# A change to a kernel

A Trainium2 kernel in raw Bass. Each change is traced through the code before it is run; then its result is given, and at the end why.

## The inputs

From the reference program:

~~~python
D_MODEL = 1024
BATCH = 1
SEQ = 256
DEPTH = 2
N_A = (DEPTH + 1) // 2
N_B = DEPTH // 2
D_RNN = D_MODEL
N_RNN_BLOCKS = 8
RNN_BLOCK = D_RNN // N_RNN_BLOCKS
CONV_WIDTH = 4
LRU_C = 8.0
N_HEADS = 16
N_KV_HEADS = 4
HEAD_DIM = 64
GROUP = N_HEADS // N_KV_HEADS
Q_DIM = N_HEADS * HEAD_DIM
KV_DIM = N_KV_HEADS * HEAD_DIM
WINDOW = 128
ATTN_BLOCK = 128
ROPE_THETA = 500000.0
ROT_DIM = HEAD_DIM // 4
D_FF = 3584
N_EXPERTS = 8
TOP_K = 2
EPS = 1e-6
NEG_INF = -1e30
kernel_name = "hybrid_rglru_swa_sink_moe_trunk"
_drawn_inputs = setup_inputs
def setup_inputs(seed: int = 0) -> dict:
    key = jax.random.key(seed)
    ks = jax.random.split(key, 32)
    u = jax.random.uniform(ks[9], (N_A, D_RNN), jnp.float32, 0.9, 0.999)
    s = u ** (1.0 / LRU_C)
    return {
        "x": _normal(ks[0], (BATCH, SEQ, D_MODEL), 1.0),
        "positions": jnp.broadcast_to(jnp.arange(SEQ, dtype=jnp.int32), (BATCH, SEQ)),
        "norm_mix": 1.0 + _normal(ks[1], (DEPTH, D_MODEL), 0.02),
        "norm_ffn": 1.0 + _normal(ks[2], (DEPTH, D_MODEL), 0.02),
        "norm_final": 1.0 + _normal(ks[3], (D_MODEL,), 0.02),
        "lru_w_in": _normal(ks[4], (N_A, D_MODEL, 2 * D_RNN), D_MODEL ** -0.5),
        "lru_conv_w": _normal(ks[5], (N_A, CONV_WIDTH, D_RNN), CONV_WIDTH ** -0.5),
        "lru_conv_b": _normal(ks[6], (N_A, D_RNN), 0.02),
        "lru_w_a": _normal(ks[7], (N_A, N_RNN_BLOCKS, RNN_BLOCK, RNN_BLOCK), RNN_BLOCK ** -0.5),
        "lru_b_a": _normal(ks[8], (N_A, D_RNN), 0.02),
        "lru_w_x": _normal(ks[10], (N_A, N_RNN_BLOCKS, RNN_BLOCK, RNN_BLOCK), RNN_BLOCK ** -0.5),
        "lru_b_x": _normal(ks[11], (N_A, D_RNN), 0.02),
        "lru_lambda": jnp.log(s) - jnp.log1p(-s),
        "lru_w_out": _normal(ks[12], (N_A, D_RNN, D_MODEL), D_RNN ** -0.5),
        "attn_w_qkv": _normal(ks[13], (N_B, D_MODEL, Q_DIM + 2 * KV_DIM), D_MODEL ** -0.5),
        "attn_b_qkv": _normal(ks[14], (N_B, Q_DIM + 2 * KV_DIM), 0.02),
        "attn_sinks": _normal(ks[15], (N_B, N_HEADS), 1.0),
        "attn_w_o": _normal(ks[16], (N_B, Q_DIM, D_MODEL), Q_DIM ** -0.5),
        "attn_b_o": _normal(ks[17], (N_B, D_MODEL), 0.02),
        "ffn_w_gate": _normal(ks[18], (N_A, D_MODEL, D_FF), D_MODEL ** -0.5),
        "ffn_w_up": _normal(ks[19], (N_A, D_MODEL, D_FF), D_MODEL ** -0.5),
        "ffn_w_down": _normal(ks[20], (N_A, D_FF, D_MODEL), D_FF ** -0.5),
        "moe_w_router": _normal(ks[21], (N_B, D_MODEL, N_EXPERTS), D_MODEL ** -0.5),
        "moe_w_gate": _normal(ks[22], (N_B, N_EXPERTS, D_MODEL, D_FF), D_MODEL ** -0.5),
        "moe_w_up": _normal(ks[23], (N_B, N_EXPERTS, D_MODEL, D_FF), D_MODEL ** -0.5),
        "moe_w_down": _normal(ks[24], (N_B, N_EXPERTS, D_FF, D_MODEL), D_FF ** -0.5),
    }
def setup_inputs(seed=0):
    import zlib
    import numpy as np
    out = dict(_drawn_inputs(seed))
    spreads = {}
    factors = {'norm_final': 2.996, 'lru_b_a': 8.0, 'lru_b_x': 7.332, 'attn_sinks': 3.223}
    for name, (base, spread) in spreads.items():
        noise = np.random.default_rng([zlib.crc32(name.encode()), seed]).standard_normal(out[name].shape)
        drawn = base * np.exp(spread * noise) if base else spread * noise
        out[name] = __import__('jax').numpy.asarray(drawn.astype(out[name].dtype))
    for name, factor in factors.items():
        out[name] = (out[name] * factor).astype(out[name].dtype)
    return out
~~~

## The kernel

This version passes the check below. Parts that the changes do not touch are left out, as marked.

~~~python
from contextlib import ExitStack
import numpy as np
import concourse.bass as bass
from concourse import mybir
P = 128
D = 1024
KC = D // P
T = 256
TT = T // P
F = 3584
E = 8
TOPK = 2
# ... lines 13 to 24 left out
SLOT = 2048
PARTS = 3
# ... lines 27 to 49 left out
ROWS = {}
# ... lines 51 to 88 left out
def trunk(nc, x, positions, params, lru_gates, lru_w_in, lru_w_out, attn_w_qkv, attn_b_qkv, attn_sinks, attn_w_o,
          ffn_w_gate, ffn_w_up, ffn_w_down, moe_w_gate, moe_w_up, moe_w_down, norm_final, consts, out):
    with ExitStack() as ctx:
        def sb(name, shape, dt=F32):
            return ctx.enter_context(nc.sbuf_tensor(name, shape, dt))
        def sem(name):
            return ctx.enter_context(nc.semaphore(name))
# ... lines 96 to 103 left out
        w_hi, w_lo = sb("w_hi", [P, PARTS, SLOT], F32R), sb("w_lo", [P, PARTS, SLOT], F32R)
# ... lines 105 to 112 left out
        mask_mem = sb("mask_mem", [P, 4 * P], BF16)
        xg_hi, xg_lo = sb("xg_hi", [P, KC, CAP], F32R), sb("xg_lo", [P, KC, CAP], F32R)
        ht_hi, ht_lo = sb("ht_hi", [P, 2, 2, CAP], F32R), sb("ht_lo", [P, 2, 2, CAP], F32R)
        cst = sb("cst", [P, NCONST])
        par = sb("par", [P, NPAR])
        small = sb("small", [P, 256])
        table = sb("table", [1, 2 + MAX_OVER], I32)
        ps = ctx.enter_context(nc.psum_tensor("ps", [P, 8, 512], F32))
        rows_in = nc.dram_tensor("rows_in", [E * CAP, D], F32).ap()
        rows_out = nc.dram_tensor("rows_out", [(E - 1) * CAP, D], F32).ap()
        def const(name, rows=P):
            a, n = CONSTS[name]
            return cst[0:rows, a:a + n]
        def param(name, c=0):
            a, _ = ROWS[name]
            return par[:, a + c:a + c + 1]
        wr = par[:, NROWS:NPAR].rearrange("p (k e) -> p k e", e=E)
        scr = ring[:, DENSE:DENSE + 4, :].rearrange("p s n -> p (s n)")
        xc = scr[:, 0:2048].rearrange("p (c t) -> p c t", c=KC)
        rr = scr[:, 2048:4096].rearrange("p (c t) -> p c t", c=KC)
        aa = scr[:, 4096:6144].rearrange("p (c t) -> p c t", c=KC)
        yy = scr[:, 6144:8192].rearrange("p (c t) -> p c t", c=KC)
        half = ROT // 2
        pos_i = scr[:, 2304:2304 + TT].bitcast(I32)
        pos_f = scr[:, 2320:2320 + TT]
        ang, turns, ang2, turns2 = (scr[:, 2560 + 32 * m:2560 + 32 * m + TT * half] for m in range(4))
        xpad = work[:, 0:4 * 260].rearrange("p (b t) -> p b t", b=4)
        asq = work[:, 1024:1024 + 4 * T].rearrange("p (c t) -> p c t", c=4)
        ix = hn[:, :, :]
        u_raw = ring[:, SLOTS - 1, :].rearrange("p (c t) -> p c t", c=KC)
# ... lines 143 to 148 stand in the diff
        k_tok = scr[:, 2560:3072].rearrange("p (b h d) -> p b h d", b=TT, h=NKV)
        v_tok = scr[:, 3072:3584].rearrange("p (b h d) -> p b h d", b=TT, h=NKV)
        kd = hn[:, :, :].rearrange("p (g m) t -> p g m t", m=2)
        q_fm = scr[:, 4608:5632].rearrange("p (n c t) -> p n c t", n=2, c=2)
        probs = scr[:, 5632:7168].rearrange("p (m n) -> p m n", m=3)
        sinks, negs = scr[:, 7168:7184], scr[:, 7184:7200]
        stat = scr[:, 7200:7328]
        rope_cos, rope_sin = (scr[:, 7328 + 128 * m:7456 + 128 * m].rearrange("p (b h m i) -> p b h m i", b=TT, h=GROUP, m=2)
                              for m in range(2))
        rms2, rstd2 = scr[:, 7584:7586], scr[:, 7586:7588]
        probs_t = ring[:, SLOTS - 1, 0:3 * 512].rearrange("p (m n) -> p m n", m=3)
        heads_tok = work[:, 0:1024].rearrange("p (n b d) -> p n b d", n=2, b=TT)
        k_twice = work[:, 1024:2048].rearrange("p (b h n) -> p b h n", b=TT, h=NKV)
        sq_all = hn[:, :, :]
        heads_hi, heads_lo = u_hi, u_lo
        mask_bf = mask_mem[:, 0:3 * P]
        ident_bf = mask_mem[:, 3 * P:4 * P]
        ffn_gu = work[:, :].rearrange("p (b f m t) -> p b f m t", b=2, f=2, m=2)
        hn_tok = work[:, :].rearrange("p (b d) -> p b d", b=TT)
        sel = sel_mem[:, 0:2 * CAP].rearrange("p (b n) -> p b n", b=TT)
        selw = sel_mem[:, 2 * CAP:4 * CAP].rearrange("p (b n) -> p b n", b=TT)
        gt = gt_mem[0:CAP, :]
        hn_flat = hn[:, :, :].rearrange("p c t -> p (c t)")
        h_tok = hn_flat[0:CAP, 0:2 * CHF].rearrange("p (b f) -> p b f", b=2)
        y_tok = hn_flat[0:CAP, 1024:2048]
        h_rows = h[:, :, :].rearrange("p c t -> p (c t)").rearrange("p (b d) -> p b d", b=TT)
        final_row = [xg_mem[:, 0:512], hn_flat[:, 512:1024]]
        x_rows = row_mem[0:CAP, :]
# ... lines 177 to 198 left out
        cmp_a, cmp_b = (sel_mem[:, 128 * m:128 * m + 128] for m in range(2))
        by_pair = [a.rearrange("p (b e j) -> p b e j", b=TT, e=E) for a in (cmp_a, cmp_b)]
        by_block = [a.rearrange("p (b n) -> p b n", b=TT) for a in (cmp_a, cmp_b)]
        earlier_twice = const("earlier").unsqueeze(1).to_broadcast([P, TT, E * E])
        rt = hn_flat[:, KC * CAP:1024]
        flags, incl, excl = (rt[:, NFLAG * m:NFLAG * (m + 1)] for m in range(3))
        over_e, base, tabf = flags[:, 0:MAX_OVER], flags[:, MAX_OVER:2 * MAX_OVER], excl[0:1, 0:2 + MAX_OVER]
        hit = rt[:, 3 * NFLAG:(3 + MAX_OVER) * NFLAG].rearrange("p (o f) -> p o f", o=MAX_OVER)
        hit2_flat = rt[:, (3 + MAX_OVER) * NFLAG:(3 + 2 * MAX_OVER) * NFLAG]
        hit2 = hit2_flat.rearrange("p (o f) -> p o f", o=MAX_OVER)
        prod = hit2_flat[:, 0:MAX_OVER * E].rearrange("p (o e) -> p o e", o=MAX_OVER)
        onehot_at = (3 + 2 * MAX_OVER) * NFLAG
        onehot = rt[:, onehot_at:onehot_at + MAX_OVER * E].rearrange("p (o e) -> p o e", o=MAX_OVER)
        rank1 = rank[:, :, 1:1 + E]
        loaded = [sem(f"loaded{s}") for s in range(SLOTS)]
        x_in, par_in, cst_in, pos_in = [sem("x_in_low"), sem("x_in_high")], sem("par_in"), sem("cst_in"), sem("pos_in")
        out_sem = sem("out_sem")
        dve_chain, act_chain = sem("dve_chain"), sem("act_chain")
        h_ready = sem("h_ready")
        rms_ready, mean_ready = sem("rms_ready"), sem("mean_ready")
        ix_done, scanned, u_hi_ready = sem("ix_done"), sem("scanned"), sem("u_hi_ready")
        hn_ready, late_sq, mean_sq, token_root, rstd_seen = (
            sem(n) for n in ("hn_ready", "late_squares", "mean_squares", "token_root", "token_rstd_ready"))
        u_raw_ready, projected, x0_low = sem("u_raw_ready"), sem("lru_projected"), sem("first_half_loaded")
        x_scaled, tap_done, conv_done = sem("x_scaled"), sem("first_tap_done"), sem("conv_done")
        gates_ready, gates_evac = sem("gates_ready"), sem("gates_evac")
        bias_half, lam_exp, neg_ready, decay_ready, tanh_ready, var_ready, root_ready = (
            sem(n) for n in ("bias_half", "lam_exp", "neg_ready", "decay_ready", "tanh_ready", "var_ready", "root_ready"))
# ... lines 227 to 232 stand in the diff
        sq_total, att_sum, att_rms, att_u_hi, att_u = (sem(n) for n in ("sq_total", "att_sum", "att_rms", "att_u_hi", "att_u"))
        bias_in, mask_ready, qkv_evac, tok_ready = (sem(n) for n in ("att_bias_in", "mask_ready", "qkv_evac", "tok_ready"))
        kd_half = sem("kd_half_done")
        t_ready, t_act, t_dve = sem("turned"), sem("turned_evac_by_act"), sem("turned_evac_by_dve")
        scores, negmax, exp_done, sink_arg = (sem(n) for n in ("scores", "negmax", "exp_done", "sink_arg"))
        heads_ps, heads_normed, heads_cast = sem("heads_ps"), sem("heads_normed"), sem("heads_cast")
        logits_ready, gap_ready, gap_exp, sel_ready, pos_ready, counted, table_ready = (
            sem(n) for n in ("logits_ready", "gap_ready", "gap_exp", "sel_ready", "pos_ready", "counted", "table_ready"))
        hn_turned, hn_tok_ready = sem("hn_turned"), sem("hn_tok_ready")
        onehot_ready, weighted_ready, gathered, xg_ready = (
            sem(n) for n in ("onehot_ready", "weighted_ready", "gathered", "xg_ready"))
        hi_done, lo_done, parts_used = sem("hi_done"), sem("lo_done"), sem("parts_used")
        m_silu, m_h, h_turned, ht_hi_ready, ht_ready, xg_hi_ready, y_staged = (
            sem(n) for n in ("moe_silu_done", "moe_h_done", "h_turned", "ht_hi_ready", "ht_ready", "xg_hi_ready", "y_staged"))
        g_turned, g_ready = sem("g_turned"), sem("g_ready")
        rows_blank, rows_normed, places_ready, dispatched, rows_back, rows_stored = (
            sem(n) for n in ("rows_blank", "rows_normed", "places_ready", "dispatched", "rows_back", "rows_stored"))
        sums_blank, firsts_in, seconds_in, half_sums, combined = (
            sem(n) for n in ("sums_blank", "firsts_in", "seconds_in", "half_sums", "combined"))
        h_turned_back, row_scattered, row_added = (sem(n) for n in ("h_turned_back", "row_scattered", "row_added"))
        final_in, row_squared, row_summed, row_rooted, row_rstd, row_weighted = (
            sem(n) for n in ("final_in", "row_squared", "row_summed", "row_rooted", "row_rstd", "row_weighted"))
        y_low_done, y_low_staged, y_high_staged = sem("y_low_done"), sem("y_low_staged"), sem("y_high_staged")
        out_by_act, out_by_dve = sem("out_by_act"), sem("out_by_dve")
        slot_of = [k % DENSE for k in range(DENSE_LOADS)]
        total = {s: 0 for s in range(SLOTS)}
        arrive = []
        for k, s in enumerate(slot_of):
# ... lines 261 to 293 left out
        TURN_AT = {(what, g): n for n, (what, g, _) in enumerate(TURNS)}
        TURN_BANK = {(what, g): 5 + n % 3 for n, (what, g, _) in enumerate(TURNS)}
        def emptied(what, g):
            n = TURN_AT[what, g]
            engine = TURNS[n][2]
            return (t_act if engine == "act" else t_dve), sum(e == engine for _, _, e in TURNS[:n + 1])
# ... lines 300 to 302 left out
        MEAN_AT = (7, 3)
        LOGIT_BANK, MEAN_BANK, RANK_BANK, TURN_BACK = 0, 2, 3, (5, 6, 7, 1)
        WO_BANK = (1, 2, 3, 4)
        block = ctx.enter_context(nc.Block())
        @block.sync
        def _(sp):
# ... lines 309 to 345 left out
            def load(i, e, at, places, first=False):
                for n, (what, c, ahead) in enumerate(places, at):
# ... lines 348 to 360 left out
            NEXT_BODY = [(what, c, 1) for what, c, _ in BODY]
# ... lines 362 to 373 left out
            for n, (b, m, _) in enumerate(QUARTERS):
# ... lines 375 to 379 left out
        def _(act):
# ... lines 381 to 428 left out
            nc.scalar.activation(rstd, ps[:, MEAN_AT[0], 0:T], ACT.Sqrt, bias=eps_col, scale=1.0 / D).then_inc(rms_ready, 1)
# ... lines 430 to 472 left out
            nc.scalar.activation(rstd, ps[:, MEAN_AT[1], 0:T], ACT.Sqrt, bias=eps_col, scale=1.0 / D).then_inc(rms_ready, 1)
# ... lines 474 to 545 left out
            def keep_tokens(g):
                act.wait_ge(hn_turned, g + 1)
                m, b = g // TT, g % TT
                nc.scalar.copy(hn_tok[:, b, 512 * m:512 * m + 512], ps[:, TURN_BACK[g], :]).then_inc(hn_tok_ready, 1)
# ... lines 550 to 552 left out
            nc.scalar.activation(mean_root, ps[:, MEAN_BANK, 0:TT], ACT.Sqrt, bias=eps_col, scale=1.0 / D).then_inc(token_root, 1)
# ... lines 554 to 563 left out
            def stage_xg(i):
                for g in range(2):
                    act.wait_ge(gathered, 2 * i + (g + 1))
                    nc.scalar.copy(xg_hi[:, 4 * g:4 * g + 4], ps[:, 4 + g, 0:4 * CAP].rearrange("p (c n) -> p c n", c=4)).then_inc(xg_hi_ready, 1)
# ... lines 568 to 646 left out
            def final_rows(q):
                nc.scalar.activation(row_root, eps_col.to_broadcast([P, TT]), ACT.Sqrt)
                for n, (b, m, _) in enumerate(QUARTERS):
# ... lines 650 to 653 left out
                act.wait_ge(row_rstd, q + 1)
                for m in range(2):
                    act.wait_ge(row_weighted, 2 * q + (m + 1))
                    rows = out_tok[:, 0, 512 * m:512 * m + 512]
                    nc.scalar.activation(rows, rows, ACT.Copy, scale=row_mean[:, 0:1]).then_inc(out_by_act, 1)
            first_lead()
            body(0, None, first=True, fetch=True)
            for i in range(E - 1):
                cross(i)
                body(i + 1, BODY_AT - 1, fetch=(i + 2 < E))
            for m in range(2):
                act.dma_start(final_row[m], norm_final.rearrange("(a d) -> a d", a=1)[:, 512 * m:512 * m + 512].to_broadcast([P, 512])).then_inc(final_in, 16)
            finish(E - 1, first=True)
            final_rows(0)
            act.wait_ge(table_ready, 1)
            n_over = act.value_load(table[0:1, 0:1], min_val=0, max_val=MAX_OVER)
            with act.Fori(0, MAX_OVER) as o:
                with act.If(o < n_over):
                    stage_xg(o + E)
                    lead(o + E)
                    body(o + E, None)
                    finish(o + E)
                    final_rows(o + 1)
        @block.vector
        def _(dve):
            links = [0]
            def link(ins):
                links[0] += 1
# ... lines 682 to 687 stand in the diff
            V.memset(small[:, 96:160], 0.0).then_inc(zero_ready, 1)
            link(V.memset(lt[:, 47:48], EPS))
            dve.wait_ge(par_in, 16)
            a, n = ROWS["lam"]
            lam = par[:, a:a + n]
            link(V.tensor_scalar(lt[:, 16:24], lam, -1.0, None, ALU.mult))
            V.tensor_tensor(lt[:, 0:8], lam, lt[:, 16:24], ALU.max).then_inc(lam_exp, 1)
            a, n = ROWS["b_a"]
            V.tensor_scalar(half_b, par[:, a:a + 2 * n], 0.5, None, ALU.mult).then_inc(bias_half, 1)
            def angles():
                dve.wait_ge(cst_in, 16)
                dve.wait_ge(pos_in, 16)
                link(V.tensor_copy(pos_f, pos_i))
                for b in range(TT):
                    link(V.tensor_scalar(ang[:, b * half:(b + 1) * half], const("inv_freq"), pos_f[:, b:b + 1], None, ALU.mult))
                V.tensor_copy(mask_bf, const("mask")).then_inc(mask_ready, 1)
                V.tensor_copy(ident_bf, const("ident")).then_inc(mask_ready, 1)
                magic = 1.5 * 2.0 ** 23
                rest, parts = 2 * np.pi, []
                for _ in range(3):
                    unit = 2.0 ** (np.floor(np.log2(rest)) - 7)
                    parts.append(float(np.floor(rest / unit) * unit))
                    rest -= parts[-1]
                parts.append(float(rest))
                link(V.tensor_scalar(turns, ang, 1.0 / (2 * np.pi), None, ALU.mult))
                link(V.tensor_scalar(turns2, turns, 0.25, magic, ALU.add, ALU.add))
                link(V.tensor_scalar(turns, turns, magic, None, ALU.add))
                link(V.tensor_scalar(turns2, turns2, -magic, None, ALU.add))
# ... lines 716 to 725 left out
            def split_dense(j):
                dve.wait_ge(hi_done, j + 1)
                V.tensor_tensor(w_lo[:, j % PARTS], ring[:, slot_at(j)], w_hi[:, j % PARTS].bitcast(F32),
# ... lines 729 to 1003 left out
            for c in range(KC):
                dve.wait_ge(parts_used, ATT_SPLITS + O_PIECE + c // 2 + 1)
                V.scalar_tensor_tensor(out=h[:, c], in0=ps[:, WO_BANK[c // 2], (c % 2) * T:(c % 2) * T + T], scalar=param("b_o", c), in1=h[:, c],
# ... lines 1007 to 1014 left out
            link(V.tensor_copy(logit, ps[:, LOGIT_BANK, 0:16].rearrange("p (b e) -> p b e", b=TT)))
# ... lines 1016 to 1053 left out
            def add_counts():
                dve.wait_ge(counted, 1)
                link(V.tensor_copy(counts_first, ps[:, LOGIT_BANK, 16:24]))
                link(V.tensor_tensor(counts, ps[:, LOGIT_BANK, 24:32], counts_first, ALU.add))
# ... lines 1058 to 1085 left out
            def split(i, n):
                part = (SPLITS + n) % PARTS
                dve.wait_ge(hi_done, PIECES * i + (SPLITS + n + 1))
                V.tensor_tensor(w_lo[:, part], ring[:, ORDER_MOE[n % SLOTS]], w_hi[:, part].bitcast(F32),
                                ALU.subtract).then_inc(lo_done, 1)
            def stage_xg(i):
                for g in range(2):
                    dve.wait_ge(xg_hi_ready, 2 * i + (g + 1))
                    V.tensor_tensor(xg_lo[:, 4 * g:4 * g + 4], ps[:, 4 + g, 0:4 * CAP].rearrange("p (c n) -> p c n", c=4),
                                    xg_hi[:, 4 * g:4 * g + 4].bitcast(F32), ALU.subtract).then_inc(xg_ready, 1)
# ... lines 1096 to 1195 left out
            def final_rows(q):
                for n, (b, m, bank) in enumerate(QUARTERS):
                    dve.wait_ge(row_scattered, 4 * q + (n + 1))
                    rows = h_rows[:, b, 512 * m:512 * m + 512]
                    V.tensor_tensor(rows, ps[:, bank, :], rows, ALU.add).then_inc(row_added, 1)
# ... lines 1201 to 1231 left out
        def _(pool):
            def squares(s):
                first = 2 * KC * s
                for c in range(KC):
# ... lines 1236 to 1239 left out
                    at = 2 if c == 0 else c % 2
                    if c >= 2 or s:
                        pool.wait_ge(sq_total, first + max(2 * c - 2, 0))
                    nc.gpsimd.tensor_tensor(sq_all[:, at], h[:, c], h[:, c], ALU.mult).then_inc(sq_total, 2 if c == 0 else 1)
                    if c:
                        pool.wait_ge(sq_total, first + 2 * c + 1)
                        nc.gpsimd.tensor_tensor(sq_all[:, 2], sq_all[:, 2], sq_all[:, at], ALU.add).then_inc(sq_total, 1)
# ... lines 1247 to 1249 left out
            for c in range(KC):
# ... lines 1251 to 1253 left out
                at = 1 + c % 2 if c else 0
                nc.gpsimd.tensor_tensor(sq_late[:, at], h[:, c], h[:, c], ALU.mult).then_inc(late_sq, 1)
                if 0 < c < 6:
                    pool.wait_ge(late_sq, 2 * c)
                    nc.gpsimd.tensor_tensor(sq_late[:, 0], sq_late[:, 0], sq_late[:, at], ALU.add).then_inc(late_sq, 1)
# ... lines 1259 to 1261 left out
            for j in range(TOPK):
                for b in range(TT):
                    at = bass.IndirectOffsetOnAxis(ap=places[:, TT * j + b:TT * j + b + 1], axis=0)
                    nc.gpsimd.indirect_dma_start(rows_in, at, hn_tok[:, b], None, bounds_check=E * CAP - 1,
# ... lines 1266 to 1270 left out
            for n, (rows, landed) in enumerate(((sums, firsts_in), (seconds, seconds_in))):
                pool.wait_ge(sums_blank, n + 1)
                for b in range(TT):
                    at = bass.IndirectOffsetOnAxis(ap=places[:, TT * n + b:TT * n + b + 1], axis=0)
                    nc.gpsimd.indirect_dma_start(rows[:, b], None, rows_out, at, bounds_check=(E - 1) * CAP - 1,
                                                 oob_is_err=False).then_inc(landed, 16)
        @block.tensor
        def _(pe):
# ... lines 1279 to 1282 left out
            def dense_parts(j):
                pe.wait_ge(hi_done, j + 1)
                return [w[:, j % PARTS] for w in (w_hi, w_lo)]
            def open_bank(bank):
                return nc.tensor.matmul(ps[:, bank, :], zero[:, 0:P], zero[:, :], start=True, stop=False, skip_group_check=True)
            def mean_square(s):
                pe.wait_ge(sq_total, 2 * KC * (s + 1))
                nc.tensor.matmul(ps[:, MEAN_AT[s], 0:T], const("ones"), sq_all[:, 2], start=True, stop=True).then_inc(mean_ready, 1)
# ... lines 1291 to 1306 left out
                            if f == 0:
                                pe.wait_ge(u_raw_ready, k + 1)
                            mm = nc.tensor.matmul(ps[:, 4 * f, 0:T], col[:, k, f * P:(f + 1) * P], u_raw[:, k],
                                                  start=(k == 0), stop=(k == KC - 1))
                mm.then_inc(projected, 1)
            def project_back(p):
                w = [a.rearrange("p (k c) -> p k c", k=KC) for a in dense_parts(p)]
                zs = (z_hi, z_lo)
                pe.wait_ge(y_scaled, p + 1)
                open_bank(p)
                for ks in (range(6), range(6, KC)) if p == 0 else (range(KC),):
                    for f in range(2):
                        for a, b in PASSES:
                            if f == 0 and b:
                                pe.wait_ge(lo_done, p + 1)
                            for k in ks:
                                if p == 0 and f == 0 and b == 0 and k % 2 == 0:
                                    pe.wait_ge(z_lo_ready if a else z_hi_ready, k // 2 + 1)
                                mm = nc.tensor.matmul(ps[:, p, f * T:(f + 1) * T], w[b][:, k, f * P:(f + 1) * P], zs[a][:, k],
                                                      start=False, stop=(k == KC - 1 and b == 1), skip_group_check=True)
                mm.then_inc(parts_used, 1)
            def gate_lru(t):
                pe.wait_ge(conv_done, t + 1)
                if t >= 3:
                    pe.wait_ge(gates_evac, 2 * (t - 2))
                else:
                    pe.wait_ge(x_scaled, 1)
                for m in range(2):
# ... lines 1335 to 1340 stand in the diff
            for p in range(1, 4):
                arrived(p)
                project_lru(p)
            arrived(GATES_AT)
            wg = ring[:, slot_of[GATES_AT], :].rearrange("p (m n d) -> p m n d", m=2, n=KC)
            for t in range(KC):
                gate_lru(t)
            for p in range(4, KC):
                arrived(p + 1)
                pe.wait_ge(x_scaled, p - 3)
                project_lru(p)
            pe.wait_ge(zero_ready, 1)
            pe.wait_ge(gates_evac, 2 * KC)
            pe.wait_ge(rms_ready, 1)
            for b in range(4, 8):
                nc.tensor.matmul(ps[:, b, :], zero[:, 0:P], zero[:, :], start=True, stop=True)
            for p in range(4):
                project_back(p)
            def ffn_parts(j):
                return dense_parts(LRU_SPLITS + j)
            def ffn_gate_up(what, c):
                j, m = FFN_AT[what, c], int(what == "up")
                w = [a.rearrange("p (k c) -> p k c", k=KC) for a in ffn_parts(j)]
                if j == 0:
                    for f in range(2):
                        open_bank(f)
                for ks in (range(6), range(6, KC)) if j == 0 else (range(KC),):
                    for a, b in PASSES:
                        if b:
                            pe.wait_ge(lo_done, LRU_SPLITS + j + 1)
                        for f in range(2):
                            for k in ks:
                                if j == 0 and f == 0 and b == 0:
                                    pe.wait_ge(u_ready if a else u_hi_ready, k + 1)
                                mm = nc.tensor.matmul(ps[:, 2 * (c % 2) + f, m * T:(m + 1) * T], w[b][:, k, f * P:(f + 1) * P], us[a][:, k],
                                                      start=(j > 1 and k == 0 and (a, b) == (0, 0)), stop=(k == KC - 1 and b == 1),
                                                      skip_group_check=(j < 2))
# ... lines 1378 to 1380 left out
            def ffn_down(c):
# ... lines 1382 to 1390 left out
                for a, b, d in order:
                    if b and not last and d == 0:
                        pe.wait_ge(lo_done, LRU_SPLITS + j + 1)
                    for f in range(2):
                        if (a, b) == (0, 0) and d == 0:
                            pe.wait_ge(f_ready, 2 * c + f + 1)
                        mm = nc.tensor.matmul(ps[:, 4 + d // 2, (d % 2) * T:(d % 2 + 1) * T], w[b][:, f, d * P:(d + 1) * P],
                                              fs[a][:, c % 2, f], start=False, stop=(last and f == 1 and b == 1), skip_group_check=True)
                    if last and b and d in (1, 3, 5):
                        mm.then_inc(f_acc, 1)
                mm.then_inc(parts_used, 1)
            for what, c in FFN_PIECES:
                if what == "down":
                    ffn_down(c)
                else:
                    if (what, c) == ("gate", 1):
                        pe.wait_ge(rms_ready, 2)
                    if what == "gate" and c >= 2:
                        pe.wait_ge(f_gu, 2 * c - 2)
                    ffn_gate_up(what, c)
            def att_parts(a):
                return [w.rearrange("p (k c) -> p k c", k=KC) for w in dense_parts(ATT_SPLITS + a)]
            def mean_squares():
                pe.wait_ge(sq_total, 6 * KC)
                for b in range(TT):
                    mm = nc.tensor.matmul(ps[:, 7, b:b + 1], sq_all[:, 2, b * P:(b + 1) * P], const("ones")[:, 0:1], start=True, stop=True)
                mm.then_inc(att_sum, 1)
            def project(a):
# ... lines 1419 to 1425 stand in the diff
                    if n:
                        pe.wait_ge(lo_done, ATT_SPLITS + a + 1)
                    for k in range(KC):
                        if a == 0 and n == 0:
# ... lines 1430 to 1436 stand in the diff
                if n >= 3:
                    pe.wait_ge(*emptied(*TURNS[n - 3][:2]))
                return TURN_BANK[what, g]
            def turn_k(n):
                pe.wait_ge(tok_ready, 4)
                bank = free_turn("k", n)
                for g in range(2):
                    for b in range(TT):
                        mm = nc.tensor.transpose(ps[:, bank, g * T + b * P:g * T + (b + 1) * P],
                                                 k_twice[:, b, 2 * n + g], ident)
                mm.then_inc(t_ready, 1)
            def turn_q(g):
                pe.wait_ge(tok_ready, 2 * g + 6)
                bank = free_turn("q", g)
                if g == 0:
                    pe.wait_ge(att_rms, 1)
                for c in range(2):
                    for b in range(TT):
                        mm = nc.tensor.transpose(ps[:, bank, c * T + b * P:c * T + (b + 1) * P],
                                                 q_tok[:, g % 2, b, 2 * c:2 * c + 2].rearrange("p h d -> p (h d)"), ident)
                mm.then_inc(t_ready, 1)
            def score(g):
                pe.wait_ge(kd_half, 4)
                pe.wait_ge(*emptied("q", g))
                pe.wait_ge(*emptied("k", g // 2))
                pe.wait_ge(mask_ready, 2)
                if g:
                    pe.wait_ge(exp_done, 9 * g)
                for m in range(3):
# ... lines 1466 to 1470 left out
                    nc.tensor.matmul(ps[:, 2 + m, :], ident_bf, mask.unsqueeze(1).to_broadcast([P, each, width]),
                                     start=True, stop=False, skip_group_check=True)
                    for at, n in enumerate(heads_in):
                        q_cols = slice(P, 2 * P) if m else slice(0, P)
                        mm = nc.tensor.matmul(ps[:, 2 + m, at * width:(at + 1) * width], q_fm[:, g % 2, n // 2, q_cols],
                                              kd[:, g, n % 2, 0:width], start=False, stop=True, skip_group_check=True)
                    mm.then_inc(scores, 1)
            def turn_probs(g):
                for m in range(3):
                    pe.wait_ge(exp_done, 9 * g + (4, 6, 8)[m])
                    bank = free_turn(f"p{m}", g)
                    for n in range(4):
                        mm = nc.tensor.transpose(ps[:, bank, n * P:(n + 1) * P], probs[:, m, n * P:(n + 1) * P], ident)
                    mm.then_inc(t_ready, 1)
            def weigh_values(g):
# ... lines 1486 to 1489 left out
                    pe.wait_ge(qkv_evac, 2 * (Q_PIECE + 2) + 2)
                for m in range(3):
                    pe.wait_ge(*emptied(f"p{m}", g))
                    if m == 0:
                        for n in range(GROUP):
                            nc.tensor.matmul(ps[:, 0, n * HD:(n + 1) * HD], probs_t[:, 0, n * P:(n + 1) * P], v_tok[:, 0, g],
                                             start=True, stop=True)
                        continue
                    for at in range(2):
                        col = T + (2 * m - 2 + at) * HD
                        for b in range(TT):
                            mm = nc.tensor.matmul(ps[:, 0, col:col + HD], probs_t[:, m, at * T + b * P:at * T + (b + 1) * P], v_tok[:, b, g],
                                                  start=(b == 0), stop=(b == 1))
                mm.then_inc(heads_ps, 1)
            def turn_heads(g):
                pe.wait_ge(heads_normed, g + 1)
                bank = free_turn("h", g)
                for c in range(2):
                    for b in range(TT):
                        mm = nc.tensor.transpose(ps[:, bank, c * T + b * P:c * T + (b + 1) * P], heads_tok[:, g % 2, b, c * P:(c + 1) * P], ident)
                mm.then_inc(t_ready, 1)
            def project_out(t, ks):
                a = O_PIECE + t
                w = att_parts(a)
                hs = (heads_hi, heads_lo)
                if 0 in ks:
                    if t == 0:
# ... lines 1517 to 1523 stand in the diff
                        pe.wait_ge(lo_done, ATT_SPLITS + a + 1)
# ... lines 1525 to 1531 stand in the diff
            project(V_PIECE)
            project(Q_PIECE)
            turn_k(0)
            turn_k(1)
            project(Q_PIECE + 1)
            turn_q(0)
            score(0)
            project(Q_PIECE + 2)
            turn_q(1)
            turn_probs(0)
            score(1)
            weigh_values(0)
            project(Q_PIECE + 3)
            turn_q(2)
            turn_probs(1)
            turn_q(3)
            score(2)
            weigh_values(1)
            turn_heads(0)
            turn_probs(2)
            score(3)
            project_out(0, (0, 1))
            weigh_values(2)
            turn_heads(1)
            turn_probs(3)
            project_out(0, (2, 3))
            turn_heads(2)
            weigh_values(3)
            project_out(0, (4, 5))
            project_out(1, range(6))
            turn_heads(3)
            project_out(2, range(4))
            project_out(0, (6, 7))
            project_out(1, (6, 7))
            project_out(2, range(4, KC))
            def logits_of(k):
# ... lines 1568 to 1581 stand in the diff
                m, b = g // TT, g % TT
                pe.wait_ge(hn_ready, 4 * m + 4)
# ... lines 1584 to 1610 stand in the diff
                    mm = nc.tensor.transpose(ps[0:CAP, BACK_BANK, b * P:(b + 1) * P], selw[:, b], ident)
                mm.then_inc(g_turned, 1)
            def parts(i, n):
                pe.wait_ge(hi_done, PIECES * i + (SPLITS + n + 1))
                return w_hi[:, (SPLITS + n) % PARTS], w_lo[:, (SPLITS + n) % PARTS]
            def low_part(i, n):
                pe.wait_ge(lo_done, PIECES * i + (SPLITS + n + 1))
            def gather(n):
                pe.wait_ge(onehot_ready, 2 * n + 2)
                for g in range(2):
                    for m in range(4):
                        c = 4 * g + m
                        for b in range(TT):
                            mm = nc.tensor.matmul(ps[:, 4 + g, m * CAP:(m + 1) * CAP], hn_tok[:, b, c * P:(c + 1) * P], sel[:, b],
                                                  start=(b == 0), stop=(b == TT - 1))
                    mm.then_inc(gathered, 1)
            def turn_rows(i, pair):
                pe.wait_ge(rows_back, 16 * i)
                for c in (2 * pair, 2 * pair + 1):
# ... lines 1630 to 1636 stand in the diff
                    for a, b in PASSES:
# ... lines 1638 to 1643 stand in the diff
            def turn_h(i, c):
                pe.wait_ge(m_h, NCH * i + (c + 1))
                for f in range(2):
                    mm = nc.tensor.transpose(ps[:, 6 + c % 2, f * CAP:(f + 1) * CAP], h_tok[:, c % 2, f * P:(f + 1) * P],
                                             cst[0:CAP, 0:CAP])
                mm.then_inc(h_turned, 1)
            def down(i, c, n, first=False, over=False, halves=False):
                w = [a.rearrange("p (f d) -> p f d", f=2) for a in parts(i, n)]
                pe.wait_ge(ht_ready, NCH * i + (c + 1))
                if c == 0 and over:
                    pe.wait_ge(y_low_staged, i - E + 1)
                    pe.wait_ge(y_high_staged, i - E + 1)
                elif c == 0 and not first:
                    pe.wait_ge(y_staged, 2 * i)
                hs = (ht_hi, ht_lo)
                for a, b in PASSES:
                    if b:
                        low_part(i, n)
                    by_half = halves and b
                    for f, g in [(f, g) for g in range(2) for f in range(2)] if by_half else [(f, g) for f in range(2) for g in range(2)]:
                        mm = nc.tensor.matmul(ps[0:CAP, 2 + g, :], hs[a][:, c % 2, f], w[b][:, f, g * 512:(g + 1) * 512],
                                              start=(c == 0 and f == 0 and (a, b) == (0, 0)),
                                              stop=(c == NCH - 1 and f == 1 and b == 1))
                        if by_half and (f, g) == (1, 0):
# ... lines 1668 to 1675 stand in the diff
                for c in range(2, NCH):
                    n = BODY_AT + 3 * (c - 2)
                    gate_up(i, c, n)
                    down(i, c - 2, n + 2, first, over)
                    if c in (8, 9, 10, 11) and to_come:
                        turn_rows(i + 1, c - 8)
                    if final and c in (7, 8, 9, 10):
                        turn_back(0, (c - 7) // 2, ((0, 1), (2, 3))[(c - 7) % 2])
                    if final and c in (11, 12):
                        turn_back(1, c - 11, range(4))
                    turn_h(i, c - 1)
            def cross(i):
                pe.wait_ge(xg_ready, 2 * i + 4)
                gate_up(i, 0, END_AT)
                down(i, NCH - 2, END_AT + 2)
                turn_h(i, NCH - 1)
                gate_up(i, 1, END_AT + 3)
                down(i, NCH - 1, END_AT + 5)
                turn_h(i + 1, 0)
            def turn_back(b, m, columns):
                if b:
                    pe.wait_ge(half_sums, m + 1)
                for c in columns:
                    mm = nc.tensor.transpose(ps[:, 4 + m, c * P:(c + 1) * P], h[:, 4 * m + c, b * P:(b + 1) * P], ident)
                if 3 in columns:
                    mm.then_inc(h_turned_back, 1)
            def scatter_rows(i, q):
                pe.wait_ge(g_ready, i - E + 2)
                pe.wait_ge(combined, TT)
                for n, (b, m, bank) in enumerate(QUARTERS):
                    if not b:
                        pe.wait_ge(y_high_staged if m else y_low_staged, i - E + 2)
                    nc.tensor.matmul(ps[:, bank, :], gt[:, b * P:(b + 1) * P], y_tok[:, 512 * m:512 * m + 512],
# ... lines 1709 to 1715 left out
            pe.wait_ge(hn_tok_ready, 4)
# ... lines 1717 to 1774 left out
~~~

## The check

Each version is built for the chip and then run in the instruction-level simulator with its race detector on. The run must end, and the outputs must be finite and agree with the reference within bounds. A version can fail by a data race, a semaphore race, a deadlock, NaN or inf, wrong values, a read of memory that it has not written, or a refusal by the build. The simulator fills memory that was never written with NaN and refuses most reads of bytes that still belong to an earlier tile.

## Change 1, to the kernel above

~~~diff
--- before.py
+++ after.py
@@ -143,6 +143,8 @@
         sq_late = xg_mem[:, 0:3 * T].rearrange("p (b t) -> p b t", b=3)
         rstd = xg_mem[:, 2 * T:3 * T]
         zero = zero_mem[:, :]
+        filler_mem = w_lo[:, 0, 0:320].bitcast(F32)
+        filler = w_lo[:, 0, 0:320].bitcast(BF16)
         cos2, sin2 = (gt_mem[:, 32 * m:32 * m + 32].rearrange("p (b m i) -> p b m i", b=TT, m=2) for m in range(2))
         bias_row = scr[:, 0:D + 2 * NKV * HD]
         q_tok = scr[:, 1536:2560].rearrange("p (n b h d) -> p n b h d", n=2, b=TT, h=GROUP)
@@ -227,6 +229,7 @@
         y_scaled, gelu_done, z_ready, z_hi_ready, z_lo_ready = (
             sem(n) for n in ("y_scaled", "gelu_done", "z_ready", "z_hi_ready", "z_lo_ready"))
         angle_ready, sin_ready, zero_ready = sem("angle_ready"), sem("sin_ready"), sem("zero_ready")
+        filler_ready = sem("filler_ready")
         u_ready, rstd_ready = sem("u_ready"), sem("rstd_ready")
         f_gu, f_silu, f_h, f_hi_ready, f_ready, f_acc = (
             sem(n) for n in ("ffn_gu_scaled", "ffn_silu_done", "ffn_h_done", "ffn_hi_ready", "ffn_h_split", "ffn_acc_ready"))
@@ -682,6 +685,7 @@
                 ins.then_inc(dve_chain, 1)
                 dve.wait_ge(dve_chain, links[0])
             V = nc.vector
+            V.memset(filler_mem, 0.0).then_inc(filler_ready, 1)
             V.memset(zero[:, :], 0.0).then_inc(zero_ready, 1)
             for b in range(4):
                 V.memset(xpad[:, b, 0:3], 0.0).then_inc(zero_ready, 1)
@@ -1335,6 +1339,9 @@
                     mm = nc.tensor.matmul(ps[:, 4 + t % 3, m * T:(m + 1) * T], wg[:, m, t], xc[:, t], start=True, stop=True)
                 mm.then_inc(gates_ready, 1)
             us = (u_hi, u_lo)
+            pe.wait_ge(filler_ready, 1)
+            for _ in range(12):
+                nc.tensor.matmul(ps[:, MEAN_AT[0], :], filler[:, 0:P], filler[:, P:P + 512], start=True, stop=True)
             project_first()
             pe.wait_ge(cst_in, 16)
             mean_square(0)
@@ -1419,7 +1426,6 @@
                 w = att_parts(a)
                 if a >= 2:
                     pe.wait_ge(qkv_evac, 2 * (a - 2) + 2)
-                open_bank(a % 2)
                 for m, n in ((0, 0), (0, 1), (1, 0)):
                     if a == V_PIECE and m:
                         mean_squares()
@@ -1430,7 +1436,8 @@
                             pe.wait_ge(att_u if m else att_u_hi, k + 1)
                         for b in range(TT):
                             mm = nc.tensor.matmul(ps[:, a % 2, b * T:(b + 1) * T], us[m][:, k, b * P:(b + 1) * P], w[n][:, k],
-                                                  start=False, stop=(k == KC - 1 and m == 1), skip_group_check=True)
+                                                  start=(b == 0 and k == 0 and (m, n) == (0, 0)), stop=(k == KC - 1 and m == 1),
+                                                  skip_group_check=True)
                 mm.then_inc(parts_used, 1)
             def free_turn(what, g):
                 n = TURN_AT[what, g]
@@ -1517,7 +1524,6 @@
                         pe.wait_ge(qkv_evac, 2 * (Q_PIECE + 3) + 2)
                     else:
                         pe.wait_ge(exp_done, 9 * NKV)
-                    open_bank(WO_BANK[t])
                 pe.wait_ge(*emptied("h", max(ks) // 2))
                 for m, n in PASSES:
                     if n:
@@ -1525,7 +1531,8 @@
                     for f in range(2):
                         for k in ks:
                             mm = nc.tensor.matmul(ps[:, WO_BANK[t], f * T:(f + 1) * T], w[n][:, k, f * P:(f + 1) * P], hs[m][:, k],
-                                                  start=False, stop=(k == KC - 1 and n == 1), skip_group_check=True)
+                                                  start=(f == 0 and k == 0 and (m, n) == (0, 0)), stop=(k == KC - 1 and n == 1),
+                                                  skip_group_check=True)
                 if KC - 1 in ks:
                     mm.then_inc(parts_used, 1)
             project(K_PIECE)
@@ -1568,14 +1575,14 @@
                 pe.wait_ge(hn_ready, k + 1)
                 for b in range(TT):
                     mm = nc.tensor.matmul(ps[:, LOGIT_BANK, b * E:(b + 1) * E], hn[:, k, b * P:(b + 1) * P], wr[:, k, :],
-                                          start=False, stop=(k == KC - 1), skip_group_check=True)
+                                          start=(k == 0 and b == 0), stop=(k == KC - 1), skip_group_check=True)
                 if k == KC - 1:
                     mm.then_inc(logits_ready, 1)
             def mean_of(at, count):
                 pe.wait_ge(late_sq, count)
                 for b in range(TT):
                     mm = nc.tensor.matmul(ps[:, MEAN_BANK, b:b + 1], sq_late[:, at, b * P:(b + 1) * P], const("ones")[:, 0:1],
-                                          start=False, stop=(at == 2), skip_group_check=True)
+                                          start=(at == 0 and b == 0), stop=(at == 2), skip_group_check=True)
                 if at == 2:
                     mm.then_inc(mean_sq, 1)
             def turn_tokens(g):
@@ -1584,27 +1591,36 @@
                 for n in range(4):
                     mm = nc.tensor.transpose(ps[:, TURN_BACK[g], n * P:(n + 1) * P], hn[:, 4 * m + n, b * P:(b + 1) * P], ident)
                 mm.then_inc(hn_turned, 1)
-            open_bank(LOGIT_BANK)
-            for k in range(4):
-                logits_of(k)
-            open_bank(MEAN_BANK)
+            def keep_busy(bank, count):
+                for _ in range(count):
+                    nc.tensor.matmul(ps[:, bank, :], ident_bf, mask_mem[:, :], start=True, stop=True)
+            logits_of(0)
+            logits_of(1)
+            keep_busy(TURN_BACK[2], 4)
+            logits_of(2)
+            keep_busy(TURN_BACK[2], 2)
+            logits_of(3)
             turn_tokens(0)
             turn_tokens(1)
+            logits_of(4)
             project_out(3, range(KC))
-            logits_of(4)
+            mean_of(0, 11)
             logits_of(5)
-            mean_of(0, 11)
-            mean_of(1, 12)
+            keep_busy(TURN_BACK[2], 3)
             logits_of(6)
             logits_of(7)
+            mean_of(1, 12)
             mean_of(2, 13)
             turn_tokens(2)
             turn_tokens(3)
+            pe.wait_ge(hn_tok_ready, 2)
+            keep_busy(TURN_BACK[1], 2)
             pe.wait_ge(sel_ready, 1)
             both = chosen.rearrange("p b e -> p (b e)")
             nc.tensor.matmul(ps[:, RANK_BANK, 0:2 * E], const("before"), both, start=True, stop=False)
             nc.tensor.matmul(ps[:, RANK_BANK, E:2 * E], const("ones"), chosen[:, 0], start=False, stop=True).then_inc(pos_ready, 1)
             nc.tensor.matmul(ps[:, LOGIT_BANK, 2 * E:4 * E], const("ones"), both, start=True, stop=True).then_inc(counted, 1)
+            keep_busy(TURN_BACK[1], 3)
             def weights_back(i):
                 pe.wait_ge(weighted_ready, 2 * (i - E + 2))
                 for b in range(TT):
@@ -1630,7 +1646,7 @@
                     mm = nc.tensor.transpose(ps[:, 4 + c // 4, c % 4 * CAP:(c % 4 + 1) * CAP], x_rows[:, c * P:(c + 1) * P], cst[0:CAP, 0:CAP])
                 if pair % 2:
                     mm.then_inc(gathered, 1)
-            def gate_up(i, c, n):
+            def gate_up(i, c, n, rows_by_half=False):
                 for m in range(2):
                     w = [a.rearrange("p (k c) -> p k c", k=KC) for a in parts(i, n + m)]
                     xs = (xg_hi, xg_lo)
@@ -1638,6 +1654,8 @@
                         if b:
                             low_part(i, n + m)
                         for k in range(KC):
+                            if rows_by_half and m == 0 and k % 4 == 0:
+                                pe.wait_ge(xg_ready if a else xg_hi_ready, 2 * i + 1 + k // 4)
                             mm = nc.tensor.matmul(ps[0:CAP, c % 2, m * CHF:(m + 1) * CHF], xs[a][:, k], w[b][:, k],
                                                   start=(k == 0 and (a, b) == (0, 0)), stop=(k == KC - 1 and b == 1))
                     mm.then_inc(parts_used, 1)
@@ -1668,8 +1686,8 @@
                             mm.then_inc(y_low_done, 1)
                 mm.then_inc(parts_used, 1)
             def lead(i):
-                pe.wait_ge(xg_ready, 2 * i + 2)
-                gate_up(i, 0, 0)
+                pe.wait_ge(xg_ready, 2 * i + 1)
+                gate_up(i, 0, 0, rows_by_half=True)
                 gate_up(i, 1, 2)
                 turn_h(i, 0)
             def body(i, to_come, first=False, final=False, over=False):
~~~

### Trace

1. The hunks in order.
 - `filler_mem` and `filler` name the first 320 words of `w_lo[:, 0]`, as F32 and as BF16.
 - A new semaphore `filler_ready` appears, with a vector memset that increments it.
 - Twelve bf16 matmuls go into bank 7 before `project_first()`.
 - `project` loses `open_bank(a % 2)`, and its first matmul takes `start`.
 - `project_out` gets the same treatment for banks 1 to 4.
 - `logits_of` (bank 0) and `mean_of` (bank 2) get the same treatment. `logits_of(4)` moves above `project_out(3)`, the means move, and `keep_busy` writes banks 7 and 6.
 - `gate_up` gains `rows_by_half`, and `lead` waits for `2 * i + 1` instead of `2 * i + 2`.

2. Filler operands. 320 words of 4 bytes are 640 bf16 elements. `filler[:, 0:P]` is 128 columns and `filler[:, P:P + 512]` covers 128 to 639, so the view is used to its last element and not past it. The memset covers the same 320 words as F32 zeros, and `pe.wait_ge(filler_ready, 1)` stands before the reads. The output is 512 fp32, one bank. Nothing unwritten is read.

3. Can bank 7 collide at that point? `project_first` uses `ps[:, 4 * f, 0:T]`, banks 0 and 4; `gate_lru` uses banks 4 to 6. The next printed user of bank 7 is `mean_square(0)` on the same queue, with `start=True`. The Trainium skill's PSUM page says matmuls start and complete in program order, so these writes land in order. ACT reads bank 7 only after `mean_ready`.

4. Who overwrites `w_lo[:, 0]` later? `split_dense(0)` writes it after `hi_done` reaches 1. Its call sites are left out. On PE, part 0 is first used by `project_back(0)`, after all the projections and gates. If the vector queue has by then consumed any PE result (`projected`, `gates_ready`), the filler reads are ordered before the write. If the split came ahead of every such wait, the order behind the twelve matmuls would have to come through another engine, such as ACT's `hi_done`. The printed lines show no such early call; this stays the least visible ordering.

5. `project` by hand. For (m, n) = (0, 0), k = 0: b = 0 has `start=True`, which clears the written-bits of the whole 2 KiB bank and writes columns 0 to 255. Then b = 1 has `start=False`, finds clear bits in 256 to 511 and overwrites. At k = 1 both halves accumulate; at (1, 0), k = 7, both add to set bits. The skill's rule of one `first_mm` per bank, with disjoint columns for the other group, is met. The wait `qkv_evac >= 2 * (a - 2) + 2` for a >= 2 remains ahead.

6. `project_out`. In the loop order (m, n), f, k, the first matmul is f = 0, k = 0 and starts the bank; f = 1, k = 0 overwrites columns 256 to 511. For t = 0 the calls are (0, 1), (2, 3), (4, 5), (6, 7): only the first contains k = 0, so later calls do not clear bits. For t = 1 and t = 2 only `range(6)` and `range(4)` contain it. The interleaved `weigh_values` writes bank 0 and the turns write banks 5 to 7, none of them banks 1 to 3. The `qkv_evac` and `exp_done` waits were not removed.

7. `logits_of`: k = 0, b = 0 starts bank 0; b = 1 overwrites columns 8 to 15. The vector engine copies columns 0 to 15, all written. Columns 16 to 31 are written by the `counted` matmul with its own start. Before logits, bank 0 held head sums; `turn_heads(3)` waited for `heads_normed >= 4`, so their reader is finished.

8. `mean_of(0, 11)`: Pool increments `late_sq` once for c = 0 and twice for c = 1 to 5, making 11; c = 6 makes 12 and c = 7 makes 13. The thresholds match slots 0, 1 and 2. Bank 2 held `project_out(1)`, read for h[2] and h[3]; 11 squares cover those chunks, so the new start follows that read. Column 1 at `at` = 0 overwrites on a clear bit. No other printed write enters bank 2 before `at` = 2.

9. Can `logits_of(4)` before `project_out(3)` hang? It waits for `hn_ready >= 5`. Chunk 4 of h waits for `parts_used` at offset c // 2 = 2, which is `project_out(2)`, complete by its final call. Only c = 6 and 7 need `project_out(3)`. A cycle needs hn[4] to be emitted after h[6]. The lines producing `hn_ready` are left out; nothing printed makes chunk 4 lag by two, and the old order already needed hn[3] before `project_out(3)`.

10. `keep_busy(TURN_BACK[2], ...)` writes bank 7. The PE turn order gives h(2) n = 20, bank 5 + 20 % 3 = 7, and h(3) n = 21, bank 5. `project_out` with ks (4, 5) waited for `emptied("h", 2)`, so bank 7 is free. `turn_tokens(2)` writes bank 7 afterwards on the same queue, so its data survives. `mask_mem` is fully written (384 mask columns plus 128 identity), with `mask_ready >= 2` waited in `score`.

11. `keep_busy(TURN_BACK[1], 2)` writes bank 6, which held `turn_tokens(1)`. The preceding `pe.wait_ge(hn_tok_ready, 2)` requires two copies. Each copy waits for `hn_turned >= g + 1`, and both come from the ACT queue, strict FIFO. With calls in g order, two means banks 5 and 6 are evacuated. The second use, count 3, follows in the same bank with no printed reader between; `turn_h` rewrites bank 6 later from PE.

12. `rows_by_half` for i = 0. `lead` waits for `xg_ready >= 1`. With a = 0, k = 0 needs `xg_hi_ready >= 1` and k = 4 needs 2: chunks 4 to 7 are in `xg_hi`. With a = 1, k = 0 needs `xg_ready >= 1` and k = 4 needs 2. m = 1 follows those waits. For i = 8 the values are 17 and 18, matching two increments per expert. Bank 5, which may still be read, is not written by `gate_up`, which uses banks 0 and 1.

13. Could the earlier start reach bank 0 before the counts are read? `add_counts` sits outside `stage_xg`, so on the vector queue it comes before both halves or after both; the looser threshold does not change which. Bank 1, read by the fourth token copy, is covered by `hn_tok_ready >= 4`.

14. No step reached a failure. The start flags follow the clear-once rule, and the new bank writes have waits. The riskiest new access is the filler read of `w_lo[:, 0]` against `split_dense(0)`; `dve.wait_ge(hi_done, j + 1)` orders it only through what ACT has waited for by then, and ACT's split calls are left out. Second is the hoisted `logits_of(4)`, closed by the c // 2 wait of chunk 4. The forecast is a pass, with a data race as the main alternative.

Verdict before the run: it passes the check (chance of passing: 77 in 100).

### Result

The version passed the check. It also gave the right result on a Trainium2 chip.

## Why change 1 passed

A near version failed with a data race:

~~~text
PsumBankConflict: PSUM bank conflict (core 0): PE WRITE(ps) and the earlier DVE READ(ps) both use PSUM bank 0, partitions 0-31, and nothing orders them: the earlier instruction is DVE instruction #401 and engine PE is only synchronized with DVE instructions through #399.
Prior Instruction I-4045 : DVE TensorTensor wait:S[dve_chain]>=106 out=[dt.float32@small_set+160:[[256, 128], [1, 8]]] in=[dt.float32@ps_set+24:[[4096, 128], [1, 8]], dt.float32@small_set+168:[[256, 128], [1, 8]]] op=AluOpType.add  update:S[dve_chain]++1
[cut]
~~~

From that version to this one:

~~~diff
--- before.py
+++ after.py
@@ -1687,4 +1687,5 @@
                 mm.then_inc(parts_used, 1)
             def lead(i):
+                pe.wait_ge(xg_ready, 2 * i + 1)
                 gate_up(i, 0, 0, rows_by_half=True)
                 gate_up(i, 1, 2)
~~~

The easiest break is the earlier start of `gate_up(i, 0, 0, rows_by_half=True)`. Its first matmul writes bank 0 (`c % 2` with c = 0). `add_counts` has the vector engine read columns 16 to 31 of that bank.

With `rows_by_half`, the first wait in the `k` loop is on `xg_hi_ready`. ACT increments it, so it orders PE behind ACT's copies and not behind the vector engine's count reads. The line that keeps the order is `pe.wait_ge(xg_ready, 2 * i + 1)` in `lead`. The vector engine increments `xg_ready` in `stage_xg`, and `add_counts` sends both reads through `link`, which waits for completion.

The near version lacks only that line. Its message names a PE write and DVE #401, an add reading `ps_set+24`. That matches `ps[:, LOGIT_BANK, 24:32]` in `add_counts`. PE was synchronized only through #399. The PE instruction is not named. The one added wait cures the race, so the write stands after that wait in PE's queue; the first matmul of `gate_up` is the first write to bank 0 there. The calls of `add_counts` and `stage_xg` are left out; the cure shows that the reads stand ahead of the first `xg_ready` increment.

The kernel before the change was protected by `pe.wait_ge(xg_ready, 2 * i + 2)`. Lowering it by one keeps the order, because nothing in `stage_xg` stands between its two increments except the wait for ACT's second half. The deciding rule, two engines on one bank with nothing ordering them, comes from the message; the Trainium skill's PSUM page says such a collision raises a hardware error.

The trace in hindsight. The forecast was right. Step 13 decided it: it asked whether the start could reach bank 0 before the counts are read, and argued that the looser threshold leaves the position of `add_counts` relative to `stage_xg` unchanged. It did not name `xg_ready` as the sole vector-engine guard once `rows_by_half` starts on `xg_hi_ready`.

Recounted: turns 20 and 21 fall in banks 7 and 5; `late_sq` reaches 11, 12 and 13; for i = 8 the thresholds are 17 and 18.

Step 14 ranked the filler read of `w_lo[:, 0]` first, where the near run met bank 0. Step 4 rested on left-out split calls, step 9 on left-out `hn_ready` lines, step 11 on the copy order. The pass settles these for the simulator; the separate chip run gave the right result.

To carry over. When a wait at the head of a PE block is loosened or replaced by a wait on another engine's semaphore, check every engine that last read the PSUM bank the block writes first, and which remaining wait orders that reader.
